# TensorEngine semaphore thresholds for the split weights of the two output-projection groups

A Trainium2 kernel in raw Bass, reviewed for correctness before it was run.

## The reference

~~~python
import math
import jax, jax.numpy as jnp
from jax import lax
import numpy as np
D_MODEL = 1024
BATCH = 1
SEQ = 256
DEPTH = 1
HEAD_DIM = 64
N_HEADS_MOBA = 8
N_HEADS_SB = 8
D_MOBA = N_HEADS_MOBA * HEAD_DIM
D_SB = N_HEADS_SB * HEAD_DIM
D_MIX = D_MOBA + D_SB
MOBA_BLOCK = 256
MOBA_TOPK = 3
MOBA_Q_CHUNK = 128
SB_Q_BLOCK = 128
REL_BUCKETS = 32
REL_MAX_DIST = 128
PEER_HEADS = 8
PEER_N_KEYS = 128
PEER_N_EXPERTS = PEER_N_KEYS * PEER_N_KEYS
PEER_D_KEY = 256
PEER_TOPK = 16
PEER_TOKEN_CHUNK = 128
PLE_DIM = 256
EPS = 1e-6
kernel_name = "hybrid_moba_stickbreak_peer_layer"
def rms_norm(x, g):
    xf = x.astype(jnp.float32)
    y = xf * lax.rsqrt(jnp.mean(xf * xf, axis=-1, keepdims=True) + EPS)
    return (y * g.astype(jnp.float32)).astype(x.dtype)
def rel_bucket(dist):
    n = jnp.maximum(dist, 0)
    max_exact = REL_BUCKETS // 2
    nf = jnp.maximum(n, 1).astype(jnp.float32)
    large = max_exact + (jnp.log(nf / max_exact) / math.log(REL_MAX_DIST / max_exact)
                         * (REL_BUCKETS - max_exact)).astype(jnp.int32)
    large = jnp.minimum(large, REL_BUCKETS - 1)
    return jnp.where(n < max_exact, n, large)
def moba_attention(q, k, v, rel_bias):
    B, S, H, Dh = q.shape
    L, C = MOBA_BLOCK, MOBA_Q_CHUNK
    n_blk = -(-S // L)
    K = min(MOBA_TOPK, n_blk)
    pad = n_blk * L - S
    kp = jnp.pad(k, ((0, 0), (0, pad), (0, 0), (0, 0)))
    vp = jnp.pad(v, ((0, 0), (0, pad), (0, 0), (0, 0)))
    k_bh = kp.reshape(B, n_blk, L, H, Dh).transpose(0, 3, 1, 2, 4)
    v_bh = vp.reshape(B, n_blk, L, H, Dh).transpose(0, 3, 1, 2, 4)
    k_mean = jnp.mean(k_bh.astype(jnp.float32), axis=3)
    n_chunks = S // C
    q_r = q.reshape(B, n_chunks, C, H, Dh)
    scale = Dh ** -0.5
    bias_t = rel_bias.T.astype(jnp.float32)
    h_idx = jnp.arange(H)
    def one_chunk(args):
        bi, c = args
        q_c = q_r[bi, c].astype(jnp.float32)
        k_b, v_b = k_bh[bi], v_bh[bi]
        t = c * C + jnp.arange(C)
        blk = (c * C) // L
        gate = jnp.einsum('chd,hnd->hcn', q_c, k_mean[bi])
        gate = jnp.where(jnp.arange(n_blk) < blk, gate, -jnp.inf)
        _, sel = lax.top_k(gate, K)
        valid = jnp.arange(K) < blk
        k_sel = k_b[h_idx[:, None, None], sel].astype(jnp.float32)
        v_sel = v_b[h_idx[:, None, None], sel].astype(jnp.float32)
        pos_sel = sel[..., None] * L + jnp.arange(L)
        b_sel = bias_t[h_idx[:, None, None, None], rel_bucket(t[None, :, None, None] - pos_sel)]
        lg_sel = jnp.einsum('chd,hckld->hckl', q_c, k_sel) * scale + b_sel
        lg_sel = jnp.where(valid[None, None, :, None], lg_sel, -jnp.inf).reshape(H, C, K * L)
        k_own = k_b[:, blk].astype(jnp.float32)
        v_own = v_b[:, blk].astype(jnp.float32)
        dist_own = t[:, None] - (blk * L + jnp.arange(L))[None, :]
        lg_own = jnp.einsum('chd,hld->hcl', q_c, k_own) * scale + bias_t[:, rel_bucket(dist_own)]
        lg_own = jnp.where(dist_own[None] >= 0, lg_own, -jnp.inf)
        probs = jax.nn.softmax(jnp.concatenate([lg_sel, lg_own], axis=-1), axis=-1)
        p_sel, p_own = probs[..., :K * L], probs[..., K * L:]
        out = (jnp.einsum('hcm,hcmd->chd', p_sel, v_sel.reshape(H, C, K * L, Dh))
               + jnp.einsum('hcl,hld->chd', p_own, v_own))
        return out.astype(v.dtype)
    b_ids = jnp.repeat(jnp.arange(B), n_chunks)
    c_ids = jnp.tile(jnp.arange(n_chunks), B)
    out = lax.map(one_chunk, (b_ids, c_ids))
    return out.reshape(B, S, H, Dh)
def stick_breaking_attention(q, k, v):
    B, S, H, Dh = q.shape
    scale = Dh ** -0.5
    outs = []
    for qb in range(S // SB_Q_BLOCK):
        q0 = qb * SB_Q_BLOCK
        kv_len = q0 + SB_Q_BLOCK
        q_b = q[:, q0:kv_len].astype(jnp.float32)
        k_b = k[:, :kv_len].astype(jnp.float32)
        v_b = v[:, :kv_len].astype(jnp.float32)
        z = jnp.einsum('bthd,bshd->bhts', q_b, k_b) * scale
        t = q0 + jnp.arange(SB_Q_BLOCK)
        strict = jnp.arange(kv_len)[None, :] < t[:, None]
        log_1m = jnp.where(strict, jax.nn.log_sigmoid(-z), 0.0)
        acc = lax.cumsum(log_1m, axis=3, reverse=True) - log_1m
        w = jnp.where(strict, jnp.exp(jax.nn.log_sigmoid(z) + acc), 0.0)
        outs.append(jnp.einsum('bhts,bshd->bthd', w, v_b).astype(q.dtype))
    return jnp.concatenate(outs, axis=1)
def peer_ffn(x, w_query, sub_keys, u_table, v_table):
    B, S, D = x.shape
    T = B * S
    xf = x.reshape(T, D)
    qk = jnp.einsum('td,dhk->thk', xf, w_query).astype(jnp.float32)
    half = PEER_D_KEY // 2
    s1 = jnp.einsum('thk,nk->thn', qk[..., :half], sub_keys[0].astype(jnp.float32))
    s2 = jnp.einsum('thk,nk->thn', qk[..., half:], sub_keys[1].astype(jnp.float32))
    v1, i1 = lax.top_k(s1, PEER_TOPK)
    v2, i2 = lax.top_k(s2, PEER_TOPK)
    cand = (v1[..., :, None] + v2[..., None, :]).reshape(T, PEER_HEADS, PEER_TOPK * PEER_TOPK)
    cand_idx = (i1[..., :, None] * PEER_N_KEYS + i2[..., None, :]).reshape(T, PEER_HEADS, -1)
    top_s, top_pos = lax.top_k(cand, PEER_TOPK)
    e_idx = jnp.take_along_axis(cand_idx, top_pos, axis=-1)
    gates = jax.nn.softmax(top_s, axis=-1)
    E = PEER_HEADS * PEER_TOPK
    n_ch = T // PEER_TOKEN_CHUNK
    xs = (xf.reshape(n_ch, PEER_TOKEN_CHUNK, D),
          e_idx.reshape(n_ch, PEER_TOKEN_CHUNK, E),
          gates.reshape(n_ch, PEER_TOKEN_CHUNK, E).astype(x.dtype))
    def one_chunk(args):
        x_c, idx_c, g_c = args
        u = u_table[idx_c]
        hid = jax.nn.gelu(jnp.einsum('cd,ced->ce', x_c, u), approximate=False)
        return jnp.einsum('ce,ced->cd', g_c * hid, v_table[idx_c])
    return lax.map(one_chunk, xs).reshape(B, S, D)
def setup_inputs(seed: int = 0) -> dict:
    key = jax.random.key(seed)
    ks = jax.random.split(key, 20)
    f = jnp.float32
    nrm = lambda k, shape, s: jax.random.normal(k, shape, f) * s
    gain = lambda k, shape: 1.0 + 0.05 * jax.random.normal(k, shape, f)
    return {
        "x": nrm(ks[0], (BATCH, SEQ, D_MODEL), 1.0),
        "p": nrm(ks[1], (DEPTH, BATCH, SEQ, PLE_DIM), 1.0),
        "rel_bias": nrm(ks[2], (REL_BUCKETS, N_HEADS_MOBA), 0.5),
        "attn_norm": gain(ks[3], (DEPTH, D_MODEL)),
        "w_in": nrm(ks[4], (DEPTH, D_MODEL, 3 * D_MIX), D_MODEL ** -0.5),
        "q_norm": gain(ks[5], (DEPTH, HEAD_DIM)),
        "k_norm": gain(ks[6], (DEPTH, HEAD_DIM)),
        "out_norm_moba": gain(ks[7], (DEPTH, D_MOBA)),
        "out_norm_sb": gain(ks[8], (DEPTH, D_SB)),
        "w_out": nrm(ks[9], (DEPTH, D_MIX, D_MODEL), D_MIX ** -0.5),
        "ffn_norm": gain(ks[10], (DEPTH, D_MODEL)),
        "peer_query": nrm(ks[11], (DEPTH, D_MODEL, PEER_HEADS, PEER_D_KEY), D_MODEL ** -0.5),
        "peer_sub_keys": nrm(ks[12], (DEPTH, 2, PEER_N_KEYS, PEER_D_KEY // 2), (PEER_D_KEY // 2) ** -0.5),
        "peer_u": nrm(ks[13], (DEPTH, PEER_N_EXPERTS, D_MODEL), D_MODEL ** -0.5),
        "peer_v": nrm(ks[14], (DEPTH, PEER_N_EXPERTS, D_MODEL), PEER_HEADS ** -0.5),
        "ple_norm": gain(ks[15], (DEPTH, D_MODEL)),
        "w_ple_gate": nrm(ks[16], (DEPTH, D_MODEL, D_MODEL), D_MODEL ** -0.5),
        "w_ple": nrm(ks[17], (DEPTH, PLE_DIM, D_MODEL), PLE_DIM ** -0.5),
    }
def reference(x, p, rel_bias, attn_norm, w_in, q_norm, k_norm, out_norm_moba, out_norm_sb,
              w_out, ffn_norm, peer_query, peer_sub_keys, peer_u, peer_v, ple_norm,
              w_ple_gate, w_ple):
    B, S, _ = x.shape
    h = x
    for i in range(DEPTH):
        xn = rms_norm(h, attn_norm[i])
        proj = xn @ w_in[i]
        qm, km, vm, qs, ks_, vs = jnp.split(proj, 6, axis=-1)
        heads = lambda t, nh: t.reshape(B, S, nh, HEAD_DIM)
        qm = rms_norm(heads(qm, N_HEADS_MOBA), q_norm[i])
        km = rms_norm(heads(km, N_HEADS_MOBA), k_norm[i])
        o_m = moba_attention(qm, km, heads(vm, N_HEADS_MOBA), rel_bias)
        o_s = stick_breaking_attention(heads(qs, N_HEADS_SB), heads(ks_, N_HEADS_SB),
                                       heads(vs, N_HEADS_SB))
        o_m = rms_norm(o_m.reshape(B, S, D_MOBA), out_norm_moba[i])
        o_s = rms_norm(o_s.reshape(B, S, D_SB), out_norm_sb[i])
        h = h + jnp.concatenate([o_m, o_s], axis=-1) @ w_out[i]
        h = h + peer_ffn(rms_norm(h, ffn_norm[i]), peer_query[i], peer_sub_keys[i],
                         peer_u[i], peer_v[i])
        gate = jax.nn.sigmoid(rms_norm(h, ple_norm[i]) @ w_ple_gate[i])
        h = h + gate * (p[i] @ w_ple[i])
    return h
_drawn_inputs = setup_inputs
def setup_inputs(seed=0):
    import zlib
    import numpy as np
    out = dict(_drawn_inputs(seed))
    spreads = {}
    factors = {'ple_norm': 8.0}
    for name, (base, spread) in spreads.items():
        noise = np.random.default_rng([zlib.crc32(name.encode()), seed]).standard_normal(out[name].shape)
        drawn = base * np.exp(spread * noise) if base else spread * noise
        out[name] = __import__('jax').numpy.asarray(drawn.astype(out[name].dtype))
    for name, factor in factors.items():
        out[name] = (out[name] * factor).astype(out[name].dtype)
    return out
~~~

## The kernel before

This version deadlocked:

~~~text
DeadlockException: Deadlock detected!
simulate(): machine quiescent with 19 timeline(s) still parked — deadlock:
  core 0 I-1300: parked on SemWait { wait: SyncWait { sync_type: semaphore, id: 129, ant_name: Some("out_done"), wait_mode: sem_ge_imm, wait_value: Some(5), wait_reg: None }, receive_overhead_ns: 7 }
  core 0 I-1302: parked on DeviceAcquire { device: Engine { engine: DVE, component: WAIT_STAGE }, role: OTHER, parts: DeviceParts { mask: 65535, mode: 0 } }
  core 0 I-158: parked on SemWait { wait: SyncWait { sync_type: semaphore, id: 126, ant_name: Some("w8_lo_ready"), wait_mode: sem_ge_imm, wait_value: Some(2), wait_reg: None }, receive_overhead_ns: 0 }
  core 0 I-2473: parked on SemWait { wait: SyncWait { sync_type: semaphore, id: 170, ant_name: Some("t_hi_ready"), wait_mode: sem_ge_imm, wait_value: Some(2), wait_reg: None }, receive_overhead_ns: 35 }
  core 0 I-2475: parked on DeviceAcquire { device: Engine { engine: Pool, component: WAIT_STAGE }, role: OTHER, parts: DeviceParts { mask: 65535, mode: 0 } }
  core 0 I-3293: parked on SemWait { wait: SyncWait { sync_type: semaphore, id: 113, ant_name: Some("w_lo_ready"), wait_mode: sem_ge_imm, wait_value: Some(7), wait_reg: None }, receive_overhead_ns: 12 }
  core 0 I-592: parked on DeviceAcquire { device: Engine { engine: Activation, component: WAIT_STAGE }, role: OTHER, parts: DeviceParts { mask: 65535, mode: 0 } }
[cut]
~~~

Parts that the change does not touch are left out, as marked.

~~~python
from contextlib import ExitStack
import numpy as np
import concourse.bass as bass
from concourse import mybir
P = 128
SEQ = 256
D = 1024
DC = D // P
TT = SEQ // P
HD = 64
NH = 8
REL = 32
N_KEYS = 128
TOPK = 16
PH = 8
PG = 2 * PH
PLE = 256
EPS = 1e-6
SCALE = HD ** -0.5
GW = 512
RING = 4
LEAD = 2
FIRST = 64
ONES_AT = 44
ONES = 4
TOPK_END = 52
EXP_AT = 52
PICKS_AT = 56
BLOCKS = ((0, 1, 16), (1, 3, 8), (4, 4, 4), (8, 8, 1))
PAIRS = sum(n * m for _, n, m in BLOCKS)
assert all(b < m for a0, n, m in BLOCKS for a in range(a0, a0 + n) for b in range(16 // (a + 1)))
SETS = SEQ // 4
assert SETS == N_KEYS - FIRST
END_PARTS = ((0, 0, 512, 0), (0, 512, 512, 1), (1, 0, 512, 2), (1, 512, 256, 3), (1, 768, 256, 0))
TAB = 384
SCORE_BANKS = (4, 5, 6, 7, 0, 1, 2, 3)
Q_M, K_M, Q_S, K_S, V_M, V_S = range(6)
OUT0, QUERY0, N_GROUPS = 6, 8, 12
def layer_program(nc, x, p_t, rel_bias, bucket_onehot, consts, gains, qk_gain, w_in, w_out, w_query,
                  subkeys_t, u_chunks, v_chunks, w_gate, w_ple, out):
    f32, f32r, u32 = mybir.dt.float32, mybir.dt.float32r, mybir.dt.uint32
    ALU, ACT, AX = mybir.AluOpType, mybir.ActivationFunctionType, mybir.AxisListType
    ctx = ExitStack()
    with ctx:
# ... lines 45 to 50 left out
        ZONE = at
        BIG = ZONE + 4 * 13312
# ... lines 53 to 67 left out
        UP = BIG + 4 * 24576
# ... lines 69 to 125 left out
        bank = [ctx.enter_context(nc.psum_tensor(f"bank{b}", [P, 512], f32)) for b in range(8)]
        table = nc.dram_tensor("bias_table", (NH, TAB), f32, kind="Internal")
# ... lines 128 to 135 left out
        def sem(name):
            return ctx.enter_context(nc.semaphore(name))
# ... lines 138 to 142 left out
        w_loaded = [sem("w_loaded0"), sem("w_loaded1")]
        w_hi_ready, w_lo_ready, w_used = sem("w_hi_ready"), sem("w_lo_ready"), sem("w_used")
        quarter_loaded = [sem(f"quarter_loaded{b}") for b in range(8)]
        quarter_hi, quarter_lo = sem("quarter_hi"), sem("quarter_lo")
# ... lines 147 to 188 left out
        def used(n):
            if n < OUT0:
                return w_used, n + 1
            return (out_done, 4 * (n - OUT0 + 1)) if n < QUERY0 else (w_used, n + 1 - (QUERY0 - OUT0))
        def split_count(n):
            return n - 1 - (n > QUERY0)
        def split(n):
            return {0: (quarter_lo, 4), 1: (quarter_lo, 8), QUERY0: (w8_lo_ready, 2)}.get(n, (w_lo_ready, split_count(n)))
        def w_source(n):
            if n < OUT0:
                return w_in[n]
            return w_out[n - OUT0] if n < QUERY0 else w_query[n - QUERY0]
        QSS, QRSTD = stats[:, 8:40], stats[:, 40:72]
        MX0, MX1, SUM = stats[:, 72:80], stats[:, 80:88], stats[:, 88:104]
        GSUM = stats[:, 104:120]
# ... lines 204 to 206 left out
        def _(sp):
# ... lines 208 to 218 left out
            def load_group(n):
                if n >= 2:
                    sp.wait_ge(*split(n - 2))
                sp.dma_start(w_raw[:, n % 2, :, :], w_source(n)).then_inc(w_loaded[n % 2], 16)
            load_group(2)
# ... lines 224 to 267 left out
        def _(act):
# ... lines 269 to 377 left out
            act.wait_ge(w_loaded[0], 16 * 4)
            act.wait_ge(*used(OUT0))
            for k in range(2):
                nc.scalar.activation(w_hi[:, 0, 4 * k:4 * k + 4, :], w_raw[:, 0, 4 * k:4 * k + 4, :],
# ... lines 382 to 521 left out
        def _(dve):
# ... lines 523 to 527 left out
            def split_group(n):
                dve.wait_ge(w_hi_ready, split_count(n))
                nc.vector.tensor_tensor(w_lo[:, n % 2, :, :], w_raw[:, n % 2, :, :],
                                        w_hi[:, n % 2, :, :].bitcast(f32), ALU.subtract).then_inc(w_lo_ready, 1)
            def mean(k, count, first, last, n):
                ss, ms, _ = norm_stats(k)
# ... lines 534 to 626 left out
            def projected(g, tt, first_part=None):
# ... lines 628 to 636 left out
                ins.then_inc(h1_ready, 1)
            dve.wait_ge(*used(OUT0))
            for tt in range(TT):
                projected(0, tt)
# ... lines 641 to 910 left out
            ones_steps(TOPK_END, ones_end)
            def one_hots(k, s):
                chosen = pick_t[:, 0, bass.ds(4 * s, 4)].unsqueeze(2).to_broadcast([P, 4, P])
                nc.gpsimd.tensor_tensor(hot_i[:, k, :, :], iota.unsqueeze(1).to_broadcast([P, 4, P]), chosen,
                                        ALU.subtract).then_inc(hot_i_diff, 1)
            pool.wait_ge(pick_t_out, 3)
            for k in range(2):
                one_hots(k, k)
            u_steps(ones_end, FIRST)
            def late_step(q, i, first=False):
                n = RING * i + q
                s = n - FIRST
                if not (first and q < 2):
                    pool.wait_ge(gates_done, s - 1)
                    one_hots(q % 2, s)
                if (q + LEAD) % RING:
                    table_lo((q + LEAD) % RING, n + LEAD)
            for q in range(RING):
                late_step(q, FIRST // RING, True)
            with pool.Fori(FIRST // RING + 1, N_KEYS // RING) as i:
                for q in range(RING):
                    late_step(q, i)
            pool.wait_ge(ple_hi, 3)
            nc.gpsimd.tensor_tensor(wp_lo[:, :, :], wp_raw[:, :, :], wp_hi[:, :, :].bitcast(f32),
                                    ALU.subtract).then_inc(ple_lo, 1)
            nc.gpsimd.tensor_tensor(pt_lo[:, :, :], pt_raw[:, :, :], pt_hi[:, :, :].bitcast(f32),
                                    ALU.subtract).then_inc(ple_lo, 1)
        @block.tensor
        def _(pe):
            mm = nc.tensor.matmul
            def transpose(src, tt, c, dst):
                return nc.tensor.transpose(dst, src[:, tt, P * c:P * (c + 1)], ident)
            def transposes(k, count):
                for tt in range(TT):
                    pe.wait_ge(xs_ready, count + tt + 1)
                    for c in range(DC):
                        ins = transpose(xs, tt, c, xt_half(k, c)[:, P * tt:P * (tt + 1)])
                        if tt and c % 2:
                            ins.then_inc(xt_done, 1)
            def three(dst, pairs, last=None):
                n = len(pairs)
                for c, ((ah, al), (bh, bl)) in enumerate(pairs):
                    mm(dst, ah, bh, start=(c == 0), stop=False)
                    mm(dst, ah, bl, start=False, stop=False)
                    ins = mm(dst, al, bh, start=False, stop=(c == n - 1))
                return ins
            def rows_group(n, b, tile_done=None, read=None):
                pe.wait_ge(*split(n))
                for tt in range(TT):
                    if read:
                        pe.wait_ge(read, tt + 1)
                    t = slice(P * tt, P * (tt + 1))
                    ins = three(bank[b + tt][:, :], [((xt_hi[:, c, t], xt_lo[:, c, t]),
                                                      (w_hi[:, n % 2, c, :], w_lo[:, n % 2, c, :])) for c in range(DC)])
                    if tile_done and tt == 0:
                        ins.then_inc(tile_done, 1)
                ins.then_inc(w_used, 1)
            def columns_group(n, b):
                pe.wait_ge(*split(n))
                for q in range(4):
                    m = slice(P * q, P * (q + 1))
                    dst = half(b + q // 2, q % 2)
                    for c in range(DC):
                        if n == QUERY0 and q == 0:
                            pe.wait_ge(xt_lo_ready, 2 * DC + c + 1)
                        mm(dst, w_hi[:, n % 2, c, m], xt_hi[:, c, :], start=(c == 0), stop=False)
                        mm(dst, w_lo[:, n % 2, c, m], xt_hi[:, c, :], start=False, stop=False)
                        ins = mm(dst, w_hi[:, n % 2, c, m], xt_lo[:, c, :], start=False, stop=(c == DC - 1))
                ins.then_inc(w_used, 1)
            pe.wait_ge(small_loaded, 48)
            transposes(0, 0)
            for c in range(DC):
                pe.wait_ge(xt_lo_ready, c + 1)
                pe.wait_ge(quarter_lo, c // 2 + 1)
                for tt in range(TT):
                    t, dst = slice(P * tt, P * (tt + 1)), bank[4 + tt][:, :]
                    mm(dst, xt_hi[:, c, t], w_hi[:, 0, c, :], start=(c == 0), stop=False)
                    mm(dst, xt_hi[:, c, t], w_lo[:, 0, c, :], start=False, stop=False)
                    ins = mm(dst, xt_lo[:, c, t], w_hi[:, 0, c, :], start=False, stop=(c == DC - 1))
            ins.then_inc(w_used, 1)
            pe.wait_ge(tab_loaded, 32)
            pe.wait_ge(table_row, 1)
            mm(bank[7][0:NH, 0:TAB], tab_in[:, TAB:TAB + NH], tab_in[:, 0:TAB], start=True, stop=True).then_inc(
                tab_made, 1)
            pe.wait_ge(tab_copied, 1)
            rows_group(K_M, 6)
            pe.wait_ge(bias_loaded, 16)
            for b in range(4):
                mm(bank[b][:, :], flip, skew[:, 2 * b:2 * b + 2, :].rearrange("p a b -> p (a b)"), start=True,
                   stop=True).then_inc(flip_done, 1)
            pe.wait_ge(group_out, 2)
            columns_group(Q_S, 4)
            pe.wait_ge(qk_normed, TT)
            pe.wait_ge(bias_ready, 4)
            for g in range(8):
                for tt in range(TT):
                    ins = nc.tensor.transpose(bank[g // 2][:, 256 * (g % 2) + P * tt:256 * (g % 2) + P * (tt + 1)],
                                              qk_nat[:, tt, 2 * g:2 * g + 2, :].rearrange("p a b -> p (a b)"), ident)
                if g % 2:
                    ins.then_inc(qkt_done, 1)
            pe.wait_ge(group_out, 4)
            columns_group(K_S, 6)
            pe.wait_ge(qkt_out, 4)
            pe.wait_ge(group_out, 7)
            for e in range(2):
                r = slice(HD * e, HD * (e + 1))
                for i in range(4):
                    if e == 0 and i == 2:
                        pe.wait_ge(group_out, 8)
                    mm(bank[3 * e + i // 2][:, 256 * (i % 2):256 * (i % 2) + 256], qkt_s[r, 4 + i, 0:P], qkt_s[r, i, :],
                       start=(i % 2 == 0), stop=True, skip_group_check=True)
                for i in range(4):
                    ins = mm(bank[3 * e + 2][:, P * i:P * (i + 1)], qkt_s[r, 4 + i, P:SEQ], qkt_s[r, i, P:SEQ],
                             start=(i == 0), stop=True, skip_group_check=True)
                ins.then_inc(z_done, 1)
            rows_group(V_M, 6, v_tile_done)
            rows_group(V_S, 6, v_tile_done, v_out)
            def softmax_scores(r, tt, first, n, b):
                width = P * (tt + 1)
                for i in range(n):
                    for e in range(2):
                        hh = first + 2 * i + e
                        rows = slice(HD * e, HD * (e + 1))
                        ins = mm(bank[b + e][:, width * i:width * (i + 1)], qkt_m[rows, hh // 2, P * tt:P * (tt + 1)],
                                 qkt_m[rows, 4 + hh // 2, 0:width], start=True, stop=True)
                ins.then_inc(qk_done, 1)
            def running_sum(e):
                pe.wait_ge(sp_masked, e + 1)
                lower, upper = sb_sp[:, e, 0:1024], sb_sp[:, e, 1024:1536]
                for b in range(2):
                    mm(bank[3 * e + b][:, :], neg_tri, lower[:, 512 * b:512 * (b + 1)], start=False, stop=False,
                       skip_group_check=True)
                    mm(bank[3 * e + b][:, :].rearrange("p (i t) -> p i t", i=2)[:, :, P:SEQ], neg_ones,
                       upper[:, 256 * b:256 * (b + 1)].rearrange("p (i t) -> p i t", i=2), start=False, stop=True,
                       skip_group_check=True)
                mm(bank[3 * e + 2][:, :], neg_tri, upper, start=False, stop=True,
                   skip_group_check=True).then_inc(cum_done, 1)
            running_sum(0)
            pe.wait_ge(v_out, 4)
            softmax_scores(0, 0, 0, 4, 6)
            running_sum(1)
            pe.wait_ge(w_exp, 3)
            softmax_scores(1, 1, 0, 2, 0)
            pe.wait_ge(qk_biased, 1)
            softmax_scores(2, 1, 4, 2, 6)
            pe.wait_ge(qk_biased, 2)
            pe.wait_ge(s_exp, 1)
            for hh in range(NH):
                ins = nc.tensor.transpose(bank[hh // 4][:, P * (hh % 4):P * (hh % 4 + 1)], s0[:, hh, :], ident)
                if hh % 4 == 3:
                    ins.then_inc(pt_done, 1)
            pe.wait_ge(qk_biased, 3)
            pe.wait_ge(w_masked, 2)
            for tt in range(TT):
                for hh in range(NH):
                    e, i = hh % 2, hh // 2
                    cols = slice(512 + HD * hh, 512 + HD * (hh + 1))
                    dst = bank[6 + tt][:, HD * hh:HD * (hh + 1)]
                    c = 256 * i + P * tt
                    ins = mm(dst, sb_w[:, e, c:c + P], v_all[:, 0, cols], start=True, stop=(tt == 0))
                    if tt:
                        ins = mm(dst, sb_w[:, e, 1024 + P * i:1024 + P * (i + 1)], v_all[:, 1, cols], start=False,
                                 stop=True)
                ins.then_inc(spv_done, 1)
            pe.wait_ge(pt_out, 2)
            for hh in range(NH):
                ins = mm(bank[0][:, HD * hh:HD * (hh + 1)], probs_t[:, hh // 4, P * (hh % 4):P * (hh % 4 + 1)],
                         v_all[:, 0, HD * hh:HD * (hh + 1)], start=True, stop=True)
            ins.then_inc(pv_done, 1)
            pe.wait_ge(w_exp, 6)
            for hh in range(NH):
                if hh % 4 == 0:
                    pe.wait_ge(s_exp, 2 + hh // 4)
                for ss in range(2):
                    c = 256 * (hh % 2) + P * ss
                    ins = nc.tensor.transpose(bank[2 + hh // 2][:, c:c + P], s1[:, hh, P * ss:P * (ss + 1)], ident)
                if hh % 2:
                    ins.then_inc(pt_done, 1)
            for hh in range(NH):
                if hh % 2 == 0:
                    pe.wait_ge(pt_out, 3 + hh // 2)
                place = (2 + hh // 2) % 4
                for ss in range(2):
                    c = 256 * (hh % 2) + P * ss
                    ins = mm(bank[1][:, HD * hh:HD * (hh + 1)], probs_t[:, place, c:c + P],
                             v_all[:, ss, HD * hh:HD * (hh + 1)], start=(ss == 0), stop=(ss == 1))
            ins.then_inc(pv_done, 1)
            for part, out_ready in ((1, spv_out), (0, pv_out)):
                pe.wait_ge(out_ready, 2)
                for c in range(4 * part, 4 * part + 4):
                    for tt in range(TT):
                        ins = transpose(o_nat, tt, c, xt_half(1, c)[:, P * tt:P * (tt + 1)])
                    if c % 2:
                        ins.then_inc(xt_done, 1)
            def projection(g, part, tt):
                pe.wait_ge(xt_lo_ready, DC + (4 if part else 8))
                t, k = slice(P * tt, P * (tt + 1)), (OUT0 + g) % 2
                three(bank[out_bank(g, part, tt)][:, :],
                      [((xt_hi[:, c, t], xt_lo[:, c, t]), (w_hi[:, k, c, :], w_lo[:, k, c, :]))
                       for c in range(4 * part, 4 * part + 4)]).then_inc(out_done, 1)
            pe.wait_ge(w_lo_ready, OUT0)
            for part in (1, 0):
                for tt in range(TT):
                    projection(0, part, tt)
            pe.wait_ge(w_lo_ready, OUT0 + 1)
            for tt in range(TT):
                for part in range(2):
                    projection(1, part, tt)
            pe.wait_ge(h1_ready, 2)
            transposes(2, TT)
            for n in range(4):
                if n == 0:
                    pe.wait_ge(h1_ready, 4)
                if n >= 2:
                    pe.wait_ge(query_ready, 2 * (n - 1))
                columns_group(QUERY0 + n, 2 * (n % 2))
            pe.wait_ge(sk_loaded, 16)
            for u in range(8):
                n, tt = u // 2, u % 2
                if tt == 0:
                    pe.wait_ge(query_ready, 2 * (n + 1))
                t = slice(P * tt, P * (tt + 1))
                for q in range(4):
                    g = 4 * n + q
                    ins = mm(bank[SCORE_BANKS[u]][:, P * q:P * (q + 1)], query[:, g, t], sk[:, g % 2, :], start=True,
                             stop=True)
                ins.then_inc(s_done, 1)
            def hidden(q):
                three(bank[4 + q][:, 0:SEQ], [((t_hi[:, q, P * c:P * (c + 1)], t_lo[:, q, P * c:P * (c + 1)]),
                                               (xt_hi[:, c, :], xt_lo[:, c, :])) for c in range(DC)]
                      ).then_inc(hid_done, 1)
            for q in range(RING):
                pe.wait_ge(*u_lo(q, 0))
                pe.wait_ge(s_out, q + 1)
                hidden(q)
            def u_steps(first, last):
                with pe.Fori(first // RING, last // RING) as i:
                    for q in range(RING):
                        pe.wait_ge(*u_lo(q, i))
                        pe.wait_ge(gelu_done, RING * i + q - RING + 1)
                        hidden(q)
            u_steps(RING, PICKS_AT)
            pe.wait_ge(hit_used, 2 * TT)
            for q in range(2):
                for tt in range(TT):
                    ins = nc.tensor.transpose(bank[q][:, P * tt:P * (tt + 1)], pick[:, tt, q, :], ident)
                ins.then_inc(pick_t_done, 1)
            pe.wait_ge(picks_ready, 1)
            for tt in range(TT):
                ins = nc.tensor.transpose(bank[2][:, P * tt:P * (tt + 1)],
                                          gate[:, tt, :, :].rearrange("p a b -> p (a b)"), ident)
            ins.then_inc(pick_t_done, 1)
            u_steps(PICKS_AT, FIRST)
            def gates(k, b, count):
                pe.wait_ge(hot_i_ready, count)
                pe.wait_ge(hot_j_ready, count)
                for q in range(4):
                    ins = mm(bank[b][:, P * q:P * (q + 1)], hot_i[:, k, q, :], hot_j[:, k, q, :], start=True,
                             stop=True)
                ins.then_inc(gates_done, 1)
            def late_step(q, i, first=False):
                n = RING * i + q
                s = n - FIRST
                pe.wait_ge(*u_lo(q, i))
                pe.wait_ge(gelu_done, n - RING + 1)
                hidden(q)
                if not first:
                    pe.wait_ge(gated, s - RING + 1)
                gates(q % 2, q, s + 1)
            for q in range(RING):
                late_step(q, FIRST // RING, True)
            with pe.Fori(FIRST // RING + 1, N_KEYS // RING) as i:
                for q in range(RING):
                    late_step(q, i)
            def expert_sum(q, i, first=False, last=False):
                if first and q < LEAD:
                    pe.wait_ge(*u_lo(q, N_KEYS // RING))
                else:
                    pe.wait_ge(t_lo_ready, v_lo + RING * i + q + 1)
                if first and q == 0:
                    pe.wait_ge(g_lo_first, 1)
                else:
                    pe.wait_ge(g_lo_ready, RING * i + q + 1)
                for tt in range(TT):
                    if first and q == 0 and tt:
                        pe.wait_ge(g_lo_ready, 1)
                    t = slice(P * tt, P * (tt + 1))
                    for w in range(2):
                        d = slice(512 * w, 512 * (w + 1))
                        dst = bank[2 * tt + w][:, :]
                        mm(dst, g_hi[:, q % 2, t], t_hi[:, q, d], start=first and q == 0, stop=False,
                           skip_group_check=True)
                        mm(dst, g_hi[:, q % 2, t], t_lo[:, q, d], start=False, stop=False, skip_group_check=True)
                        ins = mm(dst, g_lo[:, q % 2, t], t_hi[:, q, d], start=False, stop=True,
                                 skip_group_check=True)
                    if last and tt == 0:
                        ins.then_inc(v_tile0_done, 1)
                ins.then_inc(v_used, 1)
            pe.wait_ge(gated, SETS)
            for q in range(RING):
                expert_sum(q, 0, first=True)
            with pe.Fori(1, N_KEYS // RING - 1) as i:
                for q in range(RING):
                    expert_sum(q, i)
            for q in range(RING):
                expert_sum(q, N_KEYS // RING - 1, last=(q == RING - 1))
            pe.wait_ge(ple_lo, 2)
            for u in range(4):
                tt, q = u // 2, u % 2
                t, d = slice(P * tt, P * (tt + 1)), slice(512 * q, 512 * (q + 1))
                three(bank[4 + u][:, :], [((pt_hi[:, c, t], pt_lo[:, c, t]), (wp_hi[:, c, d], wp_lo[:, c, d]))
                                          for c in range(PLE // P)]).then_inc(ple_done, 1)
            for tt in range(TT):
                pe.wait_ge(h2_ready, 2 * (tt + 1))
                for c in range(DC):
                    ins = transpose(h, tt, c, end_t(tt, c))
                    if c % 4 == 3:
                        ins.then_inc(end_t_done, 1)
            pe.wait_ge(wg_lo_ready, DC)
            for u, (tt, d0, width, b) in enumerate(END_PARTS):
                t, d = slice(P * tt, P * (tt + 1)), slice(d0, d0 + width)
                dst = bank[b][:, 0:width]
                if u == 4:
                    pe.wait_ge(sig_ready, 1)
                for c in range(DC):
                    if c % 4 == 0:
                        pe.wait_ge(end_lo_ready, 2 * tt + c // 4 + 1)
                        if c == 0 and b % 2:
                            pe.wait_ge(end_lo_ready, 2 * tt + 2)
                    mm(dst, xt_hi[:, c, t], wg_hi[:, c, d], start=(c == 0), stop=False, skip_group_check=True)
                    mm(dst, xt_hi[:, c, t], wg_lo[:, c, d], start=False, stop=False, skip_group_check=True)
                    ins = mm(dst, xt_lo[:, c, t], wg_hi[:, c, d], start=False, stop=(c == DC - 1),
                             skip_group_check=True)
                ins.then_inc(gate_done, 1)
def bucket_table():
    dist = 255 - np.arange(TAB)
    n = np.maximum(dist, 0)
    exact = REL // 2
    large = exact + (np.log(np.maximum(n, 1) / exact) / np.log(128 / exact) * (REL - exact)).astype(np.int64)
    bucket = np.where(n < exact, n, np.minimum(large, REL - 1))
    bucket = np.where(dist < 0, REL, bucket)
    return (np.arange(REL + 1)[:, None] == bucket[None, :]).astype(np.float32)
def constants():
    i = np.arange(P)
    tri = np.where(i[:, None] >= i[None, :], -1.0 / SCALE, 0.0)
    return np.ascontiguousarray(np.stack(
        [np.eye(P), tri, np.full((P, P), -1.0 / SCALE), np.broadcast_to(i, (P, P)),
         np.eye(P)[::-1]], axis=1).astype(np.float32))
def by_group(w, width=GW):
    k, n = w.shape
    return np.ascontiguousarray(w.reshape(k // P, P, n // width, width).transpose(2, 1, 0, 3))
def kernel(**inputs):
    import concourse.bacc as bacc
    from concourse.bass_utils import run_bass_kernel_spmd
    a = {k: np.asarray(v) for k, v in inputs.items()}
    w_in = by_group(a["w_in"][0])[[0, 1, 3, 4, 2, 5]]
    column = lambda g: g.reshape(DC, P).T
    arrays = {
        "x": a["x"].reshape(SEQ, D),
        "p_t": a["p"].reshape(SEQ, PLE // P, P).transpose(2, 1, 0),
        "rel_bias": a["rel_bias"],
        "bucket_onehot": bucket_table(),
        "consts": constants(),
        "gains": np.stack([column(a["attn_norm"][0]),
                           column(np.concatenate([a["out_norm_moba"][0], a["out_norm_sb"][0]])),
                           column(a["ffn_norm"][0]), column(a["ple_norm"][0])], axis=1),
        "qk_gain": np.stack([np.tile(a["q_norm"][0], 2), np.tile(a["k_norm"][0], 2)], axis=1),
        "w_in": w_in,
        "w_out": by_group(a["w_out"][0]),
        "w_query": by_group(a["peer_query"][0].reshape(D, PG * P)),
        "subkeys_t": a["peer_sub_keys"][0].transpose(2, 0, 1),
        "u_chunks": a["peer_u"][0].reshape(N_KEYS, N_KEYS, DC, P).transpose(1, 3, 2, 0).reshape(N_KEYS, P, D),
        "v_chunks": a["peer_v"][0].reshape(N_KEYS, N_KEYS, D).transpose(1, 0, 2),
        "w_gate": a["w_ple_gate"][0].reshape(DC, P, D).transpose(1, 0, 2),
        "w_ple": a["w_ple"][0].reshape(PLE // P, P, D).transpose(1, 0, 2),
    }
    arrays = {k: np.ascontiguousarray(v) for k, v in arrays.items()}
    nc = bacc.Bacc("TRN2", target_bir_lowering=False, num_devices=1)
    args = [nc.dram_tensor(k, v.shape, mybir.dt.from_np(v.dtype), kind="ExternalInput").ap() for k, v in arrays.items()]
    out = nc.dram_tensor("out", (SEQ, D), mybir.dt.float32, kind="ExternalOutput").ap()
    layer_program(nc, *args, out)
    r = run_bass_kernel_spmd(nc, [arrays], core_ids=[0])
    return r.results[0]["out"].reshape(1, SEQ, D)
~~~

## The change

The weights stream through two slots as twelve groups, and each group is split into a high and a low part before the TensorEngine's three-pass matmuls. Groups 0 and 1 are split in quarters and group 8 has its own semaphore, so the position of a group on `w_lo_ready` is no longer its index. The change makes the two output-projection waits use `split(n)`, as the row and column groups and the loader already do. Each projection then waits for exactly its own weight group.

~~~diff
--- before.py
+++ after.py
@@ -1107,13 +1107,13 @@
                 t, k = slice(P * tt, P * (tt + 1)), (OUT0 + g) % 2
                 three(bank[out_bank(g, part, tt)][:, :],
                       [((xt_hi[:, c, t], xt_lo[:, c, t]), (w_hi[:, k, c, :], w_lo[:, k, c, :]))
                        for c in range(4 * part, 4 * part + 4)]).then_inc(out_done, 1)
-            pe.wait_ge(w_lo_ready, OUT0)
+            pe.wait_ge(*split(OUT0))
             for part in (1, 0):
                 for tt in range(TT):
                     projection(0, part, tt)
-            pe.wait_ge(w_lo_ready, OUT0 + 1)
+            pe.wait_ge(*split(OUT0 + 1))
             for tt in range(TT):
                 for part in range(2):
                     projection(1, part, tt)
             pe.wait_ge(h1_ready, 2)
~~~

## The check

The check is the build for the chip, then a run in the instruction-level simulator with its race detector on. The run must end, and the outputs must be finite and agree with the reference within bounds. The ways it can end:

A. it passes
B. a data race: two accesses to the same memory (SBUF, PSUM or DRAM) that nothing orders, a PSUM bank conflict among them
C. a semaphore race: a wait that different increments can meet, or an increment or clear that is not ordered with a wait and can change what the wait sees
D. deadlock or hang: instructions wait on each other for ever, whether the build finds the cycle, the simulator stops, or the run times out
E. NaN or inf turns up in an output or on the way
F. wrong values: finite, but they differ from the reference by more than the check allows
G. a read of memory that was never written or still holds another tile's data, or an access out of bounds
H. the build refuses the kernel: no space, an operand or instruction that the hardware rules do not allow, or a check of the builder such as low-precision accumulation
I. the chip stops the program with an error

## The review, before the run

**What the new waits evaluate to.** `split_count(n)` is `n - 1 - (n > QUERY0)`. Groups 2 to 7 therefore own `w_lo_ready` values 1 to 6, and groups 9, 10 and 11 own 7, 8 and 9. Groups 0 and 1 use `quarter_lo` 4 and 8, and group 8 uses `w8_lo_ready` 2. The two waits move from 6 and 7 to 5 and 6, the values of groups 6 and 7.

**The old cycle.**
- The old second wait needed 7, which is the split of group 9.
- Group 9 goes into slot 1, which group 7 still holds. Slot 1 is free only at `used(7)`, `out_done` 8.
- The PE could not raise `out_done` past 4 while it waited.
- This matches the report: the PE parked on `w_lo_ready >= 7` and a consumer on `out_done >= 5`.

**Can 6 be reached?** The loader was parked on `w8_lo_ready >= 2`, which is `split(8)`, the wait of `load_group(10)`. It had already passed `load_group(9)`, whose wait is `split(7)`, `w_lo_ready` 6. So 5 and 6 were both reached without any g=1 projection.

**Is 5 enough for g=0?** `projection` reads slot `(OUT0 + g) % 2`, which is slot 0 for group 6. `split_group(6)` waits on `w_hi_ready`, writes `w_lo` slot 0, then raises `w_lo_ready` to 5. That one wait orders both halves before the PE. In the visible code `split_group` on the VectorEngine is the only incrementer, so the increments come in order. Slot 1 gets the same at 6.

**Slot reuse.** The ScalarEngine overwrites `w_hi` slot 0 for group 8 after `act.wait_ge(*used(OUT0))`, `out_done` 4. The four g=0 projections raise exactly 4. The wait `w_loaded[0], 16 * 4` counts groups 2, 4, 6 and 8, correct with group 0 loaded in quarters. Raw slot 0 is reloaded for group 8 after `split(6)`, so its last reader has finished.

**Ordering lost by lowering the thresholds.** The g=0 projections no longer wait on `w_lo_ready` for the split of group 7, so nothing else may have leaned on that edge. The PE has already waited on `spv_out` 2, `pv_out` 2 and `pt_out` up to 6, which cover readers of the attention banks. `projection` waits on `xt_lo_ready` 12 for part 1 and 16 for part 0, matching the transpose order (part 1 first). The bodies of `out_bank` and `xt_half` are not shown, so a bank overlap cannot be excluded by line. The second wait has no such question: 7 was unreachable.

**PSUM groups.** Each projection goes through `three`, with `start` on its first matmul only. `out_bank` is keyed by g, part and tt, and the calls run one after another. The Trainium skill's PSUM page says a starting matmul clears the written bits of its whole bank in the quadrants it writes. With one group per bank that harms nothing.

**After the projections.**
- g=1 raises `out_done` 5 to 8 in order tt, then part, which fits a consumer waiting first on 5.
- Four `projected` calls fit `h1_ready` 2 and 4.
- `transposes(2, TT)` waits for `xs_ready` 3 and 4.
- `columns_group` 8 waits on `w8_lo_ready` 2, and groups 9 to 11 on 7, 8 and 9.
- `used(8)` gives `w_used` 7: six input groups plus this one.
- `load_group(11)` waits on 7, which no longer depends on a blocked PE.

**Other hard-coded counts.** The visible PE code has no other literal threshold on `w_lo_ready`. The group-0 loop uses `quarter_lo` `c // 2 + 1`, up to 4, and `K_M` uses `split(1)`.

**Numerics, shapes, memory.** No operand, layout, dtype or allocation changes, so build rules are unaffected.

**Least trusted place.** The hidden ScalarEngine and VectorEngine code for groups 9 to 11, and everything after the g=1 projections. The failed run never reached it, so a second stale count or an unordered bank reuse could surface there. The failed run did exercise the shared helpers up to group 7.

Chances: A 0.76, B 0.07, C 0.03, D 0.07, E 0.01, F 0.03, G 0.01, H 0.01, I 0.01.

Forecast: A

## The result

The version passed the check.

## Why

**Why the earlier version stopped.** In the PE's code, `pe.wait_ge(w_lo_ready, OUT0 + 1)` stands before the four `projection(1, part, tt)` calls. It is reached after the four `projection(0, part, tt)` calls, which take `out_done` to 4.

The value 7 on `w_lo_ready` is not group 7. By `return n - 1 - (n > QUERY0)`, groups 2 to 7 are 1 to 6, group 8 has `w8_lo_ready`, and group 9 is 7. So the PE waited for the split of group 9, whose slot `n % 2` is slot 1, still owed to group 7's projections. `used(7)` is `out_done` 8, and in the code shown only the PE's blocked calls raise `out_done` past 4.

The report shows both ends: a wait on `w_lo_ready` for 7 and a wait on `out_done` for 5.

**Why the new waits can be met.** `split(OUT0)` is `w_lo_ready` 5 and `split(OUT0 + 1)` is 6. The earlier PE passed `pe.wait_ge(w_lo_ready, OUT0)`, a wait for 6, before it parked at 7. Both new values were therefore reached before any g=1 projection ran. The passing run confirms that the rest of the program then ends.

**Why the new waits are enough.** `projection` reads slot `k = (OUT0 + g) % 2`. For g=0 this is slot 0, group 6. `split_group` waits on `dve.wait_ge(w_hi_ready, split_count(n))`, writes `w_lo`, and then does `.then_inc(w_lo_ready, 1)`. One count therefore covers both halves of the weights. Group 7 gets the same at 6. The activations have their own wait, `pe.wait_ge(xt_lo_ready, DC + (4 if part else 8))`.

**Why the slots stay intact.**
- For group 8 the ScalarEngine writes `w_hi[:, 0, ...]` only after `act.wait_ge(*used(OUT0))`, `out_done` 4. The g=0 projections raise exactly 4.
- The raw slot is reloaded after `sp.wait_ge(*split(n - 2))`, when its split has finished.

**The edge that was dropped.** The g=0 projections used to wait for 6, which is the split of group 7. They now wait for 5. Any access ordered only through that extra count could have become a race. The pass with the race detector on shows none in that run.

**Small slips that could break it** (not run; the hidden order of the splits decides the first two):
- `split(OUT0)` on the second wait gives 5. The g=1 projections could then read slot 1 before group 7's low part is written.
- `split(OUT0 - 1)` on the first wait gives 4, the same fault for group 6 in slot 0.
- Without `- (n > QUERY0)`, group 11 would ask for 10, while groups 2 to 7 and 9 to 11 give nine increments if each raises it once.

**What the evidence does not settle.** The second wait is the one that hung; the first was only stricter than needed and was passed. A version with only the second wait changed was not run. Most of the lines that split groups 8 to 11, and the body of `out_bank`, are left out. That group 9's high part waits on `used(7)`, and the exact place of its low split on the VectorEngine, are inferred from the helpers and the report. The pass gives no margin on the error bounds.

## On a chip

The Trainium skill's ScalarE page on activation LUTs says functions such as exp are table approximations, with measured errors up to 165 ULP, and the expert selection downstream could swap near ties. No chip run is shown, so this rests on that page and on the reference's top-k steps.

## The review in hindsight

The forecast was right, and the deciding step was turning helpers into numbers: "The two waits move from 6 and 7 to 5 and 6, the values of groups 6 and 7." With the slot of group 9 and `used(7)`, that explained the old cycle and showed that the new threshold lies outside it.

One argument was longer than needed. "Can 6 be reached?" was answered through the loader, by assigning the wait on `w8_lo_ready` for 2 to `load_group(10)`. The report does not print which engine owns that wait, nor the wait for 7. With the wait for 7 read as the PE's, the PE itself gives a shorter proof: it had to pass the old first wait, for 6, before it could park at 7.

The review also asked the right question about the lowered first threshold, whether anything "leaned on that edge". It left `out_bank` open because its body is not shown. The race-checked pass closed that for the simulated run.

## What to carry to other kernels

When some items of a stream signal on their own semaphores, an item's index and its count on the shared semaphore part ways. List the increments item by item and evaluate every literal threshold against that list, or take each wait from one helper, as here, and evaluate the helper against that list. A threshold one too high may be merely strict, or it may name an item that needs the slot the waiter still holds, which is a cycle. When a threshold is lowered, also check what else the old, stricter wait had ordered.
